# A change to a kernel

A Trainium2 kernel in Tile for eight cores. Each change is traced through the code before it is run; then its result is given, and at the end why.

## The inputs

From the reference program:

~~~python
D_MODEL = 1024
BATCH = 1
SEQ = 512
DEPTH = 1
CHUNK = 64
MIX_WIDTH = D_MODEL
POOL_WIDTH = MIX_WIDTH // 2
POOL_WINDOWS = (2, 4, 8, 16)
POOL_GROUPS = len(POOL_WINDOWS)
POOL_GROUP_DIM = POOL_WIDTH // POOL_GROUPS
ATTN_WIDTH = MIX_WIDTH - POOL_WIDTH
HEAD_DIM = 64
N_Q_HEADS = ATTN_WIDTH // HEAD_DIM
N_KV_HEADS = 2
GQA_GROUP = N_Q_HEADS // N_KV_HEADS
KV_WIDTH = N_KV_HEADS * HEAD_DIM
WINDOW = 128
WINDOW_CHUNKS = max(1, int(round(WINDOW / CHUNK)))
IN_WIDTH = POOL_WIDTH + ATTN_WIDTH + 2 * KV_WIDTH
PEER_HEADS = 8
PEER_NKEYS = 128
PEER_EXPERTS = PEER_NKEYS * PEER_NKEYS
PEER_TOPK = 16
PEER_QDIM = 256
PEER_HALF = PEER_QDIM // 2
PEER_TOKEN_BLOCK = 128
PLE_DIM = 256
LN_EPS = 1e-5
DEEPNORM_ALPHA = (2.0 * DEPTH) ** 0.25
DEEPNORM_BETA = (8.0 * DEPTH) ** -0.25
kernel_name = "hybrid_pool_swa_peer_deepnorm"
_drawn_inputs = setup_float32
def setup_float32(seed: int = 0) -> dict:
    key = jax.random.key(0)
    ks = jax.random.split(key, 24)
    f32 = jnp.float32
    D = D_MODEL
    nrm = lambda k, shape, sc: jax.random.normal(k, shape, f32) * sc
    return {
        "x": nrm(ks[0], (BATCH, SEQ, D), 1.0),
        "p": nrm(ks[1], (DEPTH, BATCH, SEQ, PLE_DIM), 1.0),
        "ln_in_g": 1.0 + nrm(ks[2], (D,), 0.02),
        "ln_in_b": nrm(ks[3], (D,), 0.02),
        "w_in": nrm(ks[4], (DEPTH, D, IN_WIDTH), D ** -0.5),
        "pool_w": nrm(ks[5], (DEPTH, POOL_GROUPS, POOL_GROUP_DIM, POOL_GROUP_DIM), POOL_GROUP_DIM ** -0.5),
        "pool_scale": 1.0 + nrm(ks[6], (DEPTH, POOL_WIDTH), 0.02),
        "attn_sinks": nrm(ks[7], (DEPTH, N_Q_HEADS), 0.5),
        "w_o": nrm(ks[8], (DEPTH, MIX_WIDTH, D), MIX_WIDTH ** -0.5 * DEEPNORM_BETA),
        "ln1_g": 1.0 + nrm(ks[9], (DEPTH, D), 0.02),
        "ln1_b": nrm(ks[10], (DEPTH, D), 0.02),
        "peer_wq": nrm(ks[11], (DEPTH, D, PEER_HEADS * PEER_QDIM), D ** -0.5),
        "peer_subkeys": nrm(ks[12], (DEPTH, PEER_HEADS, 2, PEER_NKEYS, PEER_HALF), PEER_HALF ** -0.5),
        "peer_u": nrm(ks[13], (DEPTH, PEER_EXPERTS, D), D ** -0.5),
        "peer_v": nrm(ks[14], (DEPTH, PEER_EXPERTS, D), DEEPNORM_BETA),
        "ple_w": nrm(ks[15], (DEPTH, PLE_DIM, D), PLE_DIM ** -0.5 * DEEPNORM_BETA),
        "ple_gate_w": nrm(ks[16], (DEPTH, D, D), D ** -0.5),
        "ple_gate_b": nrm(ks[17], (DEPTH, D), 0.01),
        "ln2_g": 1.0 + nrm(ks[18], (DEPTH, D), 0.02),
        "ln2_b": nrm(ks[19], (DEPTH, D), 0.02),
    }
def setup_float32(seed=0):
    import zlib
    import numpy as np
    out = dict(_drawn_inputs(seed))
    spreads = {}
    factors = {'pool_scale': 2.742,
     'attn_sinks': 18.644,
     'ple_gate_b': 57.938,
     'ln2_g': 8.472,
     'ln2_b': 8.285}
    for name, (base, spread) in spreads.items():
        noise = np.random.default_rng([zlib.crc32(name.encode()), seed]).standard_normal(out[name].shape)
        drawn = base * np.exp(spread * noise) if base else spread * noise
        out[name] = __import__('jax').numpy.asarray(drawn.astype(out[name].dtype))
    for name, factor in factors.items():
        out[name] = (out[name] * factor).astype(out[name].dtype)
    return out
def setup_inputs():
    return {k: jnp.asarray(v).astype(jnp.bfloat16) for k, v in setup_float32(0).items()}
~~~

## The kernel

This version passes the check below. Lines that stand in the diff are not repeated here, as marked.

~~~python
import ml_dtypes
import numpy as np
import concourse.bass as bass
from concourse import mybir
BF = mybir.dt.bfloat16
F32 = mybir.dt.float32
I32 = mybir.dt.int32
OP = mybir.AluOpType
AF = mybir.ActivationFunctionType
AX = mybir.AxisListType
CORES = ("core_a", "core_b", "hbm")
ALPHA = 2.0 ** 0.25
EPS = 1e-5
NC8 = 8
T = 64
D = 1024
CH = 4
TC = T // CH
def input_shard_spec():
    return {
        "p": (None, None, CORES, None),
        "peer_u": (None, CORES, None),
        "peer_v": (None, CORES, None),
    }
def _cands():
    c = [(0, j) for j in range(16)]
    c += [(i, j) for i in range(1, 4) for j in range(8)]
    c += [(i, j) for i in range(4, 8) for j in range(3)]
    c += [(i, 0) for i in range(8, 16)]
    return c
def _percore_consts():
    out = np.zeros((NC8, 128, 4 * 64 + 4 * 128), np.float32)
    q = np.arange(64)
    for c in range(NC8):
        for gi, w in enumerate((2, 4, 8, 16)):
            M = np.zeros((128, 64), np.float32)
            for t in range(64):
                gt = c * 64 + t
                cnt = min(gt + 1, w)
                for b in range(w):
                    if gt - b < 0:
                        continue
                    s = t - b
                    M[s if s >= 0 else 128 + s, t] += 1.0 / cnt
                M[t, t] -= 1.0
            out[c, :, gi * 64:(gi + 1) * 64] = M
        for j in range(4):
            for h2 in range(2):
                slope = 2.0 ** (-(2 * j + h2 + 1))
                own = -slope * np.abs(q[:, None] - np.arange(64)[None, :])
                halo = -slope * np.abs(q[:, None] - (np.arange(64)[None, :] - 64))
                if c == 0:
                    halo[:] = -1e30
                b0 = 256 + j * 128
                out[c, h2 * 64:(h2 + 1) * 64, b0:b0 + 64] = own
                out[c, h2 * 64:(h2 + 1) * 64, b0 + 64:b0 + 128] = halo
    return out.astype(ml_dtypes.bfloat16)
def kernel(tc, ins, outs):
    nc = tc.nc
    out = outs[0]
    bf = ml_dtypes.bfloat16
    selw = np.zeros((128, 135), np.float32)
    for r in range(NC8):
        for t in range(TC):
            selw[r * TC + t, 8 * t + 7] = 1.0
# ... lines 66 to 72 stand in the diff
    ci = np.broadcast_to(ci[None], (128, 256 + NCAND)).astype(np.int32)
    k_pc = nc.inline_tensor(_percore_consts(), name="k_pc")
    k_b = nc.inline_tensor(cb.astype(bf), name="k_b")
    k_f = nc.inline_tensor(np.ascontiguousarray(cf), name="k_f")
    k_i = nc.inline_tensor(np.ascontiguousarray(ci), name="k_i")
    groups = [list(range(8))]
    def bc(ap, axis, n):
        a = ap.unsqueeze(axis)
        shp = list(a.shape)
        shp[axis] = n
        return a.broadcast_to(shp)
    with (
        tc.sbuf_pool(name="sb", bufs=1) as sb,
        tc.psum_pool(name="mmp", bufs=3) as mmp,
        tc.psum_pool(name="bgp", bufs=3) as bgp,
        tc.psum_pool(name="trp", bufs=2) as trp,
    ):
        def st(shape, dt, name, tag=None):
            return sb.tile(shape, dt, name=name, tag=tag or name)
        def mm(shape=(128, 512), dt=F32):
            return mmp.tile(list(shape), dt, name="mm", tag="mm")
        def big(shape=(128, 512), dt=F32):
            return bgp.tile(list(shape), dt, name="big", tag="big")
        def tr(shape, dt):
            return trp.tile(list(shape), dt, name="tr", tag="tr")
        pid = nc.sync.partition_id()
# ... lines 99 to 120 stand in the diff
        snk = st([128, 4], BF, "snk")
# ... lines 122 to 136 stand in the diff
        wo = ins["w_o"][0]
        nc.sync.dma_start(out=w_o[:, 0:4, :], in_=wo[0:512, :].rearrange("(k p) n -> p k n", p=128))
# ... lines 139 to 146 stand in the diff
        fo = [st([128, NC8, 128], BF, f"fo{c}") for c in range(CH)]
        with tc.collective(replica_groups=groups, shared_outs=[h1a[:], *[g[:] for g in gr], *[r[:] for r in rr], *[f[:] for f in fo]], sems=1 + 3 * CH) as cc, tc.manual_schedule():
            sems = cc.sems
            def exchange(dst, src, sem, **kw):
                inc = cc.remote_dma_broadcast_einops(dst, src, remote_sem=sem, **kw)
                cc.wait_inc(sem, inc, acquire=[dst])
            def after(inst, first):
                tc.add_manual_dep(inst.ins, first.ins.name, mybir.DependencyInfo(mybir.DependencyClass.Sync, mybir.DependencyReason.DATA), reason="hold the load")
# ... lines 155 to 161 stand in the diff
                nc.vector.tensor_scalar(rstd[:], mv[:, 1:2], EPS, None, OP.add)
                nc.gpsimd.tensor_tensor(rstd[:], rstd[:], mhalf[0:npart, :], OP.pow)
# ... lines 164 to 178 stand in the diff
                ps = tr([128, 4, 128], F32)
                for k in range(4):
                    kk = hf * 4 + k
# ... lines 182 to 188 stand in the diff
            hres = st([64, D], F32, "hres", "B1")
            nc.gpsimd.tensor_tensor(hres[:], y0[0:64, :], bcs["ln_in_g"][:], OP.mult)
            nc.gpsimd.tensor_tensor(hres[:], hres[:], bcs["ln_in_b"][:], OP.add)
            uv = ins["peer_u"][0].rearrange("(a p) d -> p a d", p=128)
            uraw = [st([128, 4, D], BF, f"uraw{i}", f"A{i}") for i in range(4)]
            for i in range(2):
                nc.sync.dma_start(out=uraw[i][:], in_=uv[:, 4 * i:4 * i + 4, :])
            skr = st([128, 16, 128], BF, "skr", "S2")
            nc.sync.dma_start(out=skr[:], in_=ins["peer_subkeys"][0].rearrange("h p n d -> n (h p) d"))
            kps = mm((128, 128))
            for k in range(8):
                nc.tensor.matmul(kps[:], w_in[:, k, 1024:1152], hT[:, k, :], start=(k == 0), stop=(k == 7))
            qps = big((128, 4, 64))
            for j in range(4):
                for k in range(8):
                    nc.tensor.matmul(qps[:, j, :], w_in[:, k, 512 + j * 128:640 + j * 128], hT[:, k, 0:64], start=(k == 0), stop=(k == 7))
            kT = st([128, 2, 128], BF, "kT")
            for g in range(2):
                nc.scalar.copy(kT[0:64, g, :], kps[64 * g:64 * g + 64, :])
                nc.vector.tensor_copy(kT[64:128, g, :], kps[64 * g:64 * g + 64, :])
            qTa = st([128, 4, 64], BF, "qTa")
            nc.scalar.mul(qTa[:], qps[:], 0.125)
            vps2 = mm((128, 128))
# ... lines 212 to 229 stand in the diff
            sd = st([128, 4], F32, "sd")
            nc.vector.tensor_tensor(sd[:], snk[:], mx[:], OP.subtract)
            es = st([128, 4], F32, "es")
# ... lines 233 to 239 stand in the diff
            den = st([128, 4], F32, "den")
            nc.vector.tensor_tensor(den[:], esum[:], es[:], OP.add)
            rec = st([128, 4], F32, "rec")
            nc.vector.reciprocal(rec[:], den[:])
            pr = st([128, 4, 128], BF, "pr", "qT0")
            nc.vector.tensor_tensor(pr[:], ee[:], bc(rec[:], 2, 128), OP.mult)
            mixT = st([128, 8, 64], BF, "mixT", "B0")
            prps = tr([128, 4, 128], BF)
            for j in range(4):
                nc.tensor.transpose(prps[:, j, :], pr[:, j, :], idb)
            prT = st([128, 4, 128], BF, "prT", "qT1")
            nc.vector.tensor_copy(prT[:], prps[:])
            dps = mm((128, 4, 64))
            for g in range(4):
                nc.tensor.matmul(dps[:, g, :], usb[:, g * 128:(g + 1) * 128], pm[:, g, :], start=True, stop=True)
            dT = st([128, 4, 64], BF, "dT")
            nc.scalar.copy(dT[:], dps[:])
            ops = big((128, 4, 64))
            for g in range(2):
                for h2 in range(2):
                    nc.tensor.matmul(ops[64 * h2:64 * h2 + 64, 2 * g:2 * g + 2, :], vsb[:, 64 * g:64 * g + 64], prT[:, 2 * g:2 * g + 2, 64 * h2:64 * h2 + 64], start=True, stop=True)
            yps = mm((128, 4, 64))
            for g in range(4):
# ... lines 263 to 313 stand in the diff
            iotE = st([128, 128, TC], BF, "iotE")
            nc.gpsimd.iota(iotE[:], pattern=[[1, 128], [0, TC]], base=0, channel_multiplier=0, allow_small_or_imprecise_dtypes=True)
            wqv = ins["peer_wq"][0].rearrange("(k p) (hh h c) -> p k hh h c", p=128, hh=2, h=4)
            wqa = st([128, 8, 2, 256], BF, "wqa", "B0")
            wqb = st([128, 3, 8, 2, 256], BF, "wqb", "B1")
            wq = [wqa[:], wqb[:, 0], wqb[:, 1], wqb[:, 2]]
            for h in range(4):
# ... lines 321 to 335 stand in the diff
                for k in range(8):
                    nc.tensor.transpose(ps[:, k, :], skr[:, q4 * 8 + k, :], idb)
                if q4:
# ... lines 339 to 344 stand in the diff
                for k in range(8):
                    nc.tensor.matmul(ps[:].rearrange("p (r t) -> p r t", r=8), uraw[a // 4][:, a % 4, k * 128:(k + 1) * 128], h1a[:, :, k, :], start=(k == 0), stop=(k == 7))
                nc.scalar.activation(ga[:, a], ps[:].rearrange("p (r c t) -> p c r t", r=8, c=CH), AF.Gelu)
            sE = st([128, 4, 2, 128], F32, "sE", "SE")
            s2 = st([128, 4, 2, 128], F32, "s2", "S2")
            v16 = st([128, 4, 2, 16], F32, "v16")
            def scores(h4):
                ps = mm((128, 4, 64))
                for m in range(4):
                    for k in range(8):
                        nc.tensor.matmul(ps[:, m, :], wq[h4][:, k, m // 2, (m % 2) * 128:(m % 2) * 128 + 128], h1T[:, k, :], start=(k == 0), stop=(k == 7))
                qT = st([128, 4, 64], F32, f"qT{h4}", f"qT{h4 % 2}")
                nc.scalar.copy(qT[:], ps[:])
                return qT
            def scores2(h4, qT):
                ss = mm((128, 2, 128))
                for hh in range(2):
                    for p_ in range(2):
                        nc.tensor.matmul(ss[hh * 64:hh * 64 + 64, p_, :], qT[:, hh * 2 + p_, :], skT[:, (hh * 4 + h4) * 2 + p_, :], start=True, stop=True)
# ... lines 364 to 370 stand in the diff
            q_ = scores(0)
            q2_ = scores(1)
            scores2(0, q_)
            u_stage(2)
            scores2(1, q2_)
            q_ = scores(2)
            q2_ = scores(3)
            scores2(2, q_)
            u_stage(3)
            scores2(3, q2_)
            vt2 = st([128, 4, D], BF, "vt2", "B0")
            nc.sync.dma_start(out=vt2[:], in_=vv[:, 8:12, :])
            late = st([128, 12288], BF, "late", "B1")
            vt3 = late[:, 0:4096].rearrange("p (a d) -> p a d", a=4)
            nc.sync.dma_start(out=vt3, in_=vv[:, 12:16, :])
            oh = late[:, 4096:12288].rearrange("p (b s i t) -> p b s i t", b=2, s=2, t=TC)
            def vrows(a):
                return vt01[:, a] if a < 8 else (vt2[:, a - 8] if a < 12 else vt3[:, a - 12])
            gwv = ins["ple_gate_w"][0].rearrange("(k p) n -> p k n", p=128)
            gw = []
# ... lines 391 to 399 stand in the diff
            va = v16[:, :, 0, :]
            vb = v16[:, :, 1, :]
            nc.vector.tensor_tensor(cmb[:, :, 0:16], vb, va[:, :, 0:1].broadcast_to([128, 4, 16]), OP.add)
            nc.vector.tensor_tensor(cmb[:, :, 16:40].rearrange("p h (i j) -> p h i j", i=3), bc(vb[:, :, 0:8], 2, 3), bc(va[:, :, 1:4], 3, 8), OP.add)
            nc.vector.tensor_tensor(cmb[:, :, 40:52].rearrange("p h (i j) -> p h i j", i=4), bc(vb[:, :, 0:3], 2, 4), bc(va[:, :, 4:8], 3, 3), OP.add)
# ... lines 405 to 422 stand in the diff
            nc.vector.tensor_scalar(cij_i[:, 1, :], cflat, 15, None, OP.bitwise_and)
# ... lines 424 to 443 stand in the diff
                    sl = slice(64 * hh, 64 * hh + 64)
# ... lines 445 to 454 stand in the diff
                tsl = slice(c * TC, c * TC + TC)
                nc.vector.tensor_tensor(oa, iotE[:], bc(prs[:, 0, tsl], 1, 128), OP.is_equal)
                nc.vector.tensor_tensor(ob, iotE[:], bc(prs[:, 1, tsl], 1, 128), OP.is_equal)
                nc.vector.tensor_tensor(ob, ob, bc(prs[:, 2, tsl], 1, 128), OP.mult)
            def g_build(c):
                oa = oh[:, c % 2, 0]
                ob = oh[:, c % 2, 1]
                gsd = st([128, 128, TC], BF, f"gsd{c}", f"gsd{c % 2}")
                for q4 in range(TC // 4):
                    ps = mm((128, 4, 128))
                    for tt in range(4):
                        t_ = q4 * 4 + tt
                        nc.tensor.matmul(ps[:, tt, :], ob[:, :, t_], oa[:, :, t_], start=True, stop=True)
# ... lines 468 to 484 stand in the diff
            onehots(3)
            plw = st([128, 2, D], BF, "plw", "A2")
            u_stage(13)
            g_build(3)
            u_stage(14)
            u_stage(15)
            nc.sync.dma_start(out=plw[:], in_=ins["ple_w"][0].rearrange("(k p) n -> p k n", p=128))
            def ga_mult(c):
                for a4 in range(4):
                    gsl = ga[:, a4 * 4:a4 * 4 + 4, c]
                    nc.vector.tensor_tensor(gsl, gsl, gr[c][:].rearrange("p r a t -> p a r t")[:, a4 * 4:a4 * 4 + 4], OP.mult)
            pT = st([128, 2, 64], BF, "pT")
            pps = tr([128, 2, 64], BF)
            for k in range(2):
                nc.tensor.transpose(pps[:, k, :], ptok[:, k * 128:(k + 1) * 128], idb[0:64, 0:64])
            nc.vector.tensor_scalar(pT[:], pps[:], 0.5, None, OP.mult)
            ga_mult(0)
            fin = st([64, D], F32, "fin", "S2")
            sg = st([64, D], F32, "sg", "SE")
            for hf in range(2):
# ... lines 505 to 513 stand in the diff
                nc.vector.scalar_tensor_tensor(sg[:, sl], sg[:, sl], 1.0, pp[:], OP.add, OP.mult)
                nc.vector.scalar_tensor_tensor(fin[:, sl], h1r[:, sl], ALPHA, sg[:, sl], OP.mult, OP.add)
            fin2 = st([128, CH, 128], F32, "fin2")
            for c in range(CH):
                nc.sync.dma_start(out=fin2[:, c, :], in_=fin[c * TC:c * TC + TC, :].rearrange("t (u n) -> t u n", u=8))
            gb2 = st([128, 2, 128], BF, "gb2")
            for n, nm in enumerate(("ln2_g", "ln2_b")):
# ... lines 521 to 528 stand in the diff
                    nc.tensor.matmul(ps[:], ga[:, a, c].rearrange("p r t -> p (r t)"), vrows(a)[:, sl], start=(a == 0), stop=(a == 15))
                return ps
            def fsum(c):
                fp = mm((128, 128))
# ... lines 533 to 560 stand in the diff
                rs = st([128, D], BF, f"rs{c}", f"eq{c % 2}")
                ps = v_half(c, 0)
                nc.scalar.copy(rs[:, 0:512], ps[:])
                if c + 1 < CH:
# ... lines 565 to 573 stand in the diff
~~~

## The check

Each version is built for the chip and then run in the instruction-level simulator with its race detector on. The run must end, and the outputs must be finite and agree with the reference within bounds. A version can fail by a data race, a semaphore race, a deadlock, NaN or inf, wrong values, a read of memory that it has not written, or a refusal by the build. The simulator fills memory that was never written with NaN and refuses most reads of bytes that still belong to an earlier tile. Tile gives a tile its slot at its first write; tiles of one tag take their slots in the order in which the code first writes them, while other ready work may be reordered; a deadlock over slots is found when the kernel is built.

## Change 1, to the kernel above

~~~diff
--- before.py
+++ after.py
@@ -66,7 +66,8 @@
     eye = np.eye(128, dtype=np.float32)
     cb = np.concatenate([eye, selw, np.broadcast_to(np.repeat(np.arange(16), 16)[None], (128, 256))], axis=1)
     pi = np.arange(128)
-    cf = np.concatenate([eye, (pi[:, None] // 8 == pi[None, :] // 8) * 0.125], axis=1).astype(np.float32)
+    grp = (pi[:, None] // 8 == pi[None, :] // 8) / float(D)
+    cf = np.concatenate([eye, grp, -grp, ALPHA * eye[:, 0:64]], axis=1).astype(np.float32)
     cands = _cands()
     NCAND = len(cands)
     ci = np.concatenate([np.tile(np.arange(128), 2), [16 * i + j for i, j in cands]])
@@ -99,22 +100,33 @@
         xt = st([128, D], BF, "xt", "X")
         x2 = ins["x"][0]
         nc.sync.dma_start(out=xt[0:64, :], in_=x2[bass.ds(pid * 64, 64), :])
-        nc.sync.dma_start(out=xt[64:128, :], in_=x2[bass.ds(((pid + 7) % 8) * 64, 64), :])
+        pid_a = nc.scalar.partition_id()
+        nc.scalar.dma_start(out=xt[64:128, :], in_=x2[bass.ds(((pid_a + 7) % 8) * 64, 64), :])
         w_in = st([128, 8, 1280], BF, "w_in", "C0")
         wi = ins["w_in"][0].rearrange("(k p) n -> p k n", p=128)
         nc.sync.dma_start(out=w_in[:, :, 512:1280], in_=wi[:, :, 512:1280])
+        pc = st([128, 768], BF, "pc")
+        nc.sync.dma_start(out=pc[:], in_=k_pc[bass.ds(pid, 1), :, :].squeeze(0))
+        pm = pc[:, 0:256].rearrange("p (g t) -> p g t", g=4)
+        abias = pc[:, 256:768].rearrange("p (j k) -> p j k", j=4)
         nc.sync.dma_start(out=w_in[:, :, 0:512], in_=wi[:, :, 0:512])
+        bcs = {}
+        for nm, src in [("ln_in_g", ins["ln_in_g"][:]), ("ln_in_b", ins["ln_in_b"][:])]:
+            t_ = st([64, D], BF, "bc_" + nm, "bc" + nm[-2:])
+            nc.sync.dma_start(out=t_[:], in_=src.partition_broadcast(64))
+            bcs[nm] = t_
         vrow = st([36, 128], BF, "vrow")
         vsrc = [(ins["ln_in_g"][:], 8), (ins["ln_in_b"][:], 8), (ins["ln1_g"][0], 8), (ins["ln1_b"][0], 8), (ins["pool_scale"][0], 4)]
         for n, (src, cnt) in enumerate(vsrc):
-            eng = nc.scalar if n < 3 else nc.gpsimd
-            eng.dma_start(out=vrow[8 * n:8 * n + cnt, :], in_=src.rearrange("(a p) -> a p", p=128))
+            nc.gpsimd.dma_start(out=vrow[8 * n:8 * n + cnt, :], in_=src.rearrange("(a p) -> a p", p=128))
         kb = st([128, 128 + 135 + 256], BF, "kb")
         nc.scalar.dma_start(out=kb[:], in_=k_b[:, :])
-        kf = st([128, 256], F32, "kf")
+        kf = st([128, 448], F32, "kf")
         nc.scalar.dma_start(out=kf[:], in_=k_f[:, :])
         idf = kf[:, 0:128]
         grp8 = kf[:, 128:256]
+        ngrp8 = kf[:, 256:384]
+        aeye = kf[0:64, 384:448]
         idb = kb[:, 0:128]
         selw_t = kb[:, 128:263]
         iot16 = kb[:, 263:].rearrange("p (i k) -> p i k", i=16)
@@ -122,15 +134,6 @@
         sk2 = ins["attn_sinks"][0].rearrange("(m g) -> g m", g=2)
         nc.gpsimd.dma_start(out=snk[0:64, :], in_=sk2[0:1, :].squeeze(0).partition_broadcast(64))
         nc.gpsimd.dma_start(out=snk[64:128, :], in_=sk2[1:2, :].squeeze(0).partition_broadcast(64))
-        bcs = {}
-        for nm, src in [("ln_in_g", ins["ln_in_g"][:]), ("ln_in_b", ins["ln_in_b"][:])]:
-            t_ = st([64, D], BF, "bc_" + nm, "bc" + nm[-2:])
-            nc.gpsimd.dma_start(out=t_[:], in_=src.partition_broadcast(64))
-            bcs[nm] = t_
-        pc = st([128, 768], BF, "pc")
-        nc.sync.dma_start(out=pc[:], in_=k_pc[bass.ds(pid, 1), :, :].squeeze(0))
-        pm = pc[:, 0:256].rearrange("p (g t) -> p g t", g=4)
-        abias = pc[:, 256:768].rearrange("p (j k) -> p j k", j=4)
         pw = st([128, 4, 128], BF, "pw")
         nc.sync.dma_start(out=pw[:], in_=ins["pool_w"][0].rearrange("g c d -> c g d"))
         w_o = st([128, 8, D], BF, "w_o", "C1")
@@ -139,8 +142,10 @@
         nc.sync.dma_start(out=w_o[:, 4:8, :], in_=wo[512:1024, :].rearrange("(k p) n -> p k n", p=128))
         mhalf = st([128, 1], F32, "mhalf")
         nc.vector.memset(mhalf[:], -0.5)
-        ones1 = st([1, 64], BF, "ones1")
-        nc.vector.memset(ones1[:], 1.0)
+        one1 = st([1, 130], F32, "one1")
+        nc.vector.memset(one1[:, 0:128], 1.0)
+        nc.vector.memset(one1[:, 128:129], 0.0)
+        nc.vector.memset(one1[:, 129:130], EPS)
         h1a = st([128, NC8, 8, T], BF, "h1a")
         gr = [st([128, NC8, 16, TC], BF, f"gr{c}") for c in range(CH)]
         rr = [st([128, D], BF, f"rr{c}") for c in range(CH)]
@@ -155,7 +160,7 @@
             def ln_stats(halves, npart, name):
                 stats = st([npart, 2, 6], F32, name + "_st")
                 for i, s in enumerate(halves):
-                    nc.vector.bn_stats(stats[:, i, :], s() if callable(s) else s)
+                    nc.vector.bn_stats(stats[:, i, :], s)
                 mv = st([npart, 2], F32, name + "_mv")
                 nc.vector.bn_aggr(mv[:], stats[:])
                 rstd = st([npart, 1], F32, name + "_rs")
@@ -164,15 +169,15 @@
                 nmr = st([npart, 1], F32, name + "_nm")
                 nc.vector.scalar_tensor_tensor(nmr[:], mv[:, 0:1], -1.0, rstd[:], OP.mult, OP.mult)
                 return mv, rstd, nmr
-            def normalize(y, src, mv, rstd, nmr):
-                nc.scalar.activation(y[:, 512:1024], src[:, 512:1024], AF.Identity, scale=rstd[:], bias=nmr[:])
-                nc.vector.tensor_scalar(y[:, 0:512], src[:, 0:512], mv[:, 0:1], rstd[:], OP.subtract, OP.mult)
+            def normalize(y, lo, hi, mv, rstd, nmr):
+                nc.scalar.activation(y[:, 512:1024], hi, AF.Identity, scale=rstd[:], bias=nmr[:])
+                nc.vector.tensor_scalar(y[:, 0:512], lo, mv[:, 0:1], rstd[:], OP.subtract, OP.mult)
             mv, rstd, nmr = ln_stats([xt[:, 0:512], xt[:, 512:1024]], 128, "ln0")
             vps = tr([128, 36], BF)
             nc.tensor.transpose(vps[:], vrow[:], idb[0:36, 0:36])
             vec = st([128, 36], F32, "vec")
             y0 = st([128, D], F32, "y0", "A3")
-            normalize(y0, xt, mv, rstd, nmr)
+            normalize(y0, xt[:, 0:512], xt[:, 512:1024], mv, rstd, nmr)
             nc.vector.tensor_copy(vec[:], vps[:])
             hT = st([128, 8, 128], BF, "hT", "eq1")
             for hf in range(2):
@@ -182,7 +187,7 @@
                     nc.tensor.transpose(ps[:, k, :], y0[:, kk * 128:(kk + 1) * 128], idf)
                 for k in range(4):
                     kk = hf * 4 + k
-                    if k % 2 == 0:
+                    if hf == 0:
                         nc.vector.tensor_scalar(hT[:, kk, :], ps[:, k, :], vec[:, kk:kk + 1], vec[:, 8 + kk:9 + kk], OP.mult, OP.add)
                     else:
                         nc.scalar.activation(hT[:, kk, :], ps[:, k, :], AF.Identity, scale=vec[:, kk:kk + 1], bias=vec[:, 8 + kk:9 + kk])
@@ -212,18 +217,21 @@
             for k in range(8):
                 nc.tensor.matmul(vps2[:], hT[:, k, :], w_in[:, k, 1152:1280], start=(k == 0), stop=(k == 7))
             sps = mm((128, 4, 128))
+            nc.tensor.matmul(sps[:], idb, abias, start=True, stop=False)
             for j in range(4):
-                nc.tensor.matmul(sps[0:64, j, :], qTa[0:64, j, :], kT[0:64, j // 2, :], start=True, stop=True)
-                nc.tensor.matmul(sps[64:128, j, :], qTa[64:128, j, :], kT[64:128, j // 2, :], start=True, stop=True)
+                for h2 in range(2):
+                    hs = slice(64 * h2, 64 * h2 + 64)
+                    nc.tensor.matmul(sps[hs, j, :], qTa[hs, j, :], kT[hs, j // 2, :], start=False, stop=(j == 3 and h2 == 1))
             vsb = st([128, 128], BF, "vsb")
             nc.scalar.copy(vsb[:], vps2[:])
             ups = big()
             for k in range(8):
                 nc.tensor.matmul(ups[:], hT[:, k, :], w_in[:, k, 0:512], start=(k == 0), stop=(k == 7))
-            ssb = st([128, 4, 128], F32, "ssb", "eq0")
-            nc.vector.tensor_tensor(ssb[:], sps[:], abias, OP.add)
+            wps = [big((64, 512)), big((64, 512))]
+            for hf in range(2):
+                nc.tensor.matmul(wps[hf][:], aeye, hres[:, hf * 512:hf * 512 + 512], start=True, stop=False)
             mx = st([128, 4], F32, "mx")
-            nc.vector.tensor_reduce(mx[:], ssb[:], AX.X, OP.max)
+            nc.vector.tensor_reduce(mx[:], sps[:], AX.X, OP.max)
             nc.vector.tensor_tensor(mx[:], mx[:], snk[:], OP.max)
             nmx = st([128, 4], F32, "nmx")
             nc.vector.tensor_scalar(nmx[:], mx[:], -1.0, None, OP.mult)
@@ -233,7 +241,7 @@
             ee = st([128, 4, 128], BF, "ee")
             esum = st([128, 4], F32, "esum")
             for j in range(4):
-                nc.scalar.activation(ee[:, j, :], ssb[:, j, :], AF.Exp, bias=nmx[:, j:j + 1], accum_out=esum[:, j:j + 1])
+                nc.scalar.activation(ee[:, j, :], sps[:, j, :], AF.Exp, bias=nmx[:, j:j + 1], accum_out=esum[:, j:j + 1])
             nc.scalar.activation(es[:], sd[:], AF.Exp)
             usb = st([128, 512], BF, "usb")
             nc.scalar.copy(usb[:], ups[:])
@@ -263,51 +271,48 @@
                 nc.tensor.matmul(yps[:, g, :], pw[:, g, :], dT[:, g, :], start=True, stop=True)
             nc.scalar.copy(mixT[:, 4:8, :], ops[:])
             nc.vector.tensor_tensor(mixT[:, 0:4, :], yps[:], bc(vec[:, 32:36], 2, 64), OP.mult)
-            r1 = hres
-            wps = [big((64, 512)), big((64, 512))]
             for kh in (1, 0):
                 for hf in range(2):
                     for k in range(4 * kh, 4 * kh + 4):
-                        nc.tensor.matmul(wps[hf][:], mixT[:, k, :], w_o[:, k, hf * 512:hf * 512 + 512], start=(k == 4), stop=(k == 3))
-            def r1_half(hf):
-                sl = slice(hf * 512, hf * 512 + 512)
-                nc.vector.scalar_tensor_tensor(r1[:, sl], hres[:, sl], ALPHA, wps[hf][:], OP.mult, OP.add)
-                return r1[:, sl]
+                        nc.tensor.matmul(wps[hf][:], mixT[:, k, :], w_o[:, k, hf * 512:hf * 512 + 512], start=False, stop=(k == 3))
             for nm, src in [("ln1_g", ins["ln1_g"][0]), ("ln1_b", ins["ln1_b"][0])]:
                 t_ = st([64, D], BF, "bc_" + nm, "bc" + nm[-2:])
                 nc.sync.dma_start(out=t_[:], in_=src.partition_broadcast(64))
                 bcs[nm] = t_
-            ki = st([128, 256 + NCAND], I32, "ki")
-            nc.sync.dma_start(out=ki[:], in_=k_i[:, :])
-            ptok = st([64, 256], BF, "ptok")
-            nc.sync.dma_start(out=ptok[:], in_=ins["p"][0, 0])
-            gb = st([1, D], BF, "gb", "X")
-            nc.sync.dma_start(out=gb[:], in_=ins["ple_gate_b"][:, :])
-            def u_transpose(a, eng):
-                ps = tr([128, 8, 128], BF)
+            nc.sync.dma_start(out=uraw[2][:], in_=uv[:, 8:12, :])
+            def u_transpose(a, eng, pool=None, evac=True):
+                ps = (pool or tr)([128, 8, 128], BF)
                 for k in range(8):
                     nc.tensor.transpose(ps[:, k, :], uraw[a // 4][:, a % 4, k * 128:(k + 1) * 128], idb)
                 dst = uraw[a // 4][:, a % 4, :]
                 src = ps[:].rearrange("p k e -> p (k e)")
-                if eng is nc.scalar:
-                    nc.scalar.copy(dst, src)
-                else:
-                    nc.vector.tensor_copy(dst, src)
-            u_transpose(0, nc.scalar)
-            mv1, rs1, nm1 = ln_stats([lambda: r1_half(0), lambda: r1_half(1)], 64, "ln1")
+                def ev():
+                    if eng is nc.scalar:
+                        nc.scalar.copy(dst, src)
+                    else:
+                        nc.vector.tensor_copy(dst, src)
+                if not evac:
+                    return ev
+                ev()
+            u_transpose(0, nc.scalar, mm)
+            u_transpose(1, nc.scalar, mm)
+            ev2 = u_transpose(2, nc.vector, mm, evac=False)
+            mv1, rs1, nm1 = ln_stats([wps[0][:], wps[1][:]], 64, "ln1")
             h1T = st([128, 8, T], BF, "h1T")
             y1 = st([64, D], F32, "y1", "C0")
-            normalize(y1, r1, mv1, rs1, nm1)
-            ps = tr([128, 8, 64], F32)
-            for kk in (4, 5, 6, 7, 0, 1, 2, 3):
-                nc.tensor.transpose(ps[:, kk, :], y1[:, kk * 128:(kk + 1) * 128], kf[0:64, 0:64])
-            for kk in (4, 5, 6, 7, 0, 1, 2, 3):
-                if kk % 2 == 0:
-                    nc.vector.tensor_scalar(h1T[:, kk, :], ps[:, kk, :], vec[:, 16 + kk:17 + kk], vec[:, 24 + kk:25 + kk], OP.mult, OP.add)
-                else:
-                    nc.scalar.activation(h1T[:, kk, :], ps[:, kk, :], AF.Identity, scale=vec[:, 16 + kk:17 + kk], bias=vec[:, 24 + kk:25 + kk])
+            normalize(y1, wps[0][:], wps[1][:], mv1, rs1, nm1)
+            tl = st([128, 4, 64], F32, "tl", "eq0")
+            ph = tr([128, 4, 64], F32)
+            for k in range(4):
+                nc.tensor.transpose(ph[:, k, :], y1[:, (4 + k) * 128:(5 + k) * 128], kf[0:64, 0:64])
+            pl = tr([128, 4, 64], F32)
+            for k in range(4):
+                nc.tensor.transpose(pl[:, k, :], y1[:, k * 128:(k + 1) * 128], kf[0:64, 0:64])
+            for k in range(4, 8):
+                hold = nc.scalar.activation(h1T[:, k, :], ph[:, k - 4, :], AF.Identity, scale=vec[:, 16 + k:17 + k], bias=vec[:, 24 + k:25 + k])
+            nc.vector.tensor_tensor(tl[:], pl[:], bc(vec[:, 16:20], 2, 64), OP.mult)
+            nc.vector.tensor_tensor(h1T[:, 0:4, :], tl[:], bc(vec[:, 24:28], 2, 64), OP.add)
             exchange(h1a[:], h1T[:], sems[0], repeat="R p k t -> S p R k t")
-            ag = cc.last_trigger
             h1r = st([64, D], F32, "h1r")
             nc.gpsimd.tensor_tensor(h1r[:], y1[:], bcs["ln1_g"][:], OP.mult)
             nc.gpsimd.tensor_tensor(h1r[:], h1r[:], bcs["ln1_b"][:], OP.add)
@@ -321,15 +326,21 @@
                 for hh in range(2):
                     ld = nc.sync.dma_start(out=wq[h][:, :, hh, :], in_=wqv[:, :, hh, h, :])
                     if h == 0 and hh == 0:
-                        after(ld, ag)
-            for i in range(2, 4):
-                nc.sync.dma_start(out=uraw[i][:], in_=uv[:, 4 * i:4 * i + 4, :])
+                        after(ld, hold)
+                if h == 0:
+                    ki = st([128, 256 + NCAND], I32, "ki")
+                    nc.sync.dma_start(out=ki[:], in_=k_i[:, :])
+            ptok = st([64, 256], BF, "ptok")
+            nc.sync.dma_start(out=ptok[:], in_=ins["p"][0, 0])
+            gb = st([64, D], BF, "gb", "bc_g")
+            nc.sync.dma_start(out=gb[:], in_=ins["ple_gate_b"][0].partition_broadcast(64))
+            nc.sync.dma_start(out=uraw[3][:], in_=uv[:, 12:16, :])
             vv = ins["peer_v"][0].rearrange("(a p) d -> p a d", p=128)
             vt01 = st([128, 8, D], BF, "vt01", "C0")
             nc.sync.dma_start(out=vt01[:, 0:4], in_=vv[:, 0:4, :])
             nc.sync.dma_start(out=vt01[:, 4:8], in_=vv[:, 4:8, :])
-            for a in range(1, 8):
-                u_transpose(a, nc.vector if a % 2 else nc.scalar)
+            ev2()
+            u_transpose(3, nc.scalar)
             skT = st([128, 16, 128], F32, "skT")
             for q4 in range(2):
                 ps = tr([128, 8, 128], BF)
@@ -339,6 +350,8 @@
                     nc.scalar.copy(skT[:, q4 * 8:q4 * 8 + 8, :], ps[:])
                 else:
                     nc.vector.tensor_copy(skT[:, q4 * 8:q4 * 8 + 8, :], ps[:])
+            for a in range(4, 12):
+                u_transpose(a, nc.vector if a % 2 else nc.scalar, mm if a % 2 else tr)
             ga = st([128, 16, CH, NC8, TC], BF, "ga", "C1")
             def u_stage(a):
                 ps = big()
@@ -364,7 +377,9 @@
                 nc.vector.scalar_tensor_tensor(sE[:, h4].bitcast(I32), ss[:].bitcast(I32), -128, ki[:, 0:256].rearrange("p (a n) -> p a n", a=2), OP.bitwise_and, OP.bitwise_or)
                 for p_ in range(2):
                     nc.vector.max(v16[:, h4, p_, 0:8], sE[:, h4, p_, :])
+                for p_ in range(2):
                     nc.vector.match_replace(s2[:, h4, p_, :], v16[:, h4, p_, 0:8], sE[:, h4, p_, :], -3.0e38)
+                for p_ in range(2):
                     nc.vector.max(v16[:, h4, p_, 8:16], s2[:, h4, p_, :])
             u_stage(0)
             u_stage(1)
@@ -391,9 +406,7 @@
             for i in range(2):
                 t_ = st([128, 4, D], BF, f"gw{i}", f"A{i}")
                 gw.append(t_)
-            u_transpose(8, nc.scalar)
             u_stage(4)
-            u_transpose(9, nc.scalar)
             u_stage(5)
             cmb = st([128, 4, NCAND], F32, "cmb")
             cm2 = st([128, 4, NCAND], F32, "cm2")
@@ -405,18 +418,20 @@
             nc.vector.tensor_tensor(cmb[:, :, 52:60], va[:, :, 8:16], vb[:, :, 0:1].broadcast_to([128, 4, 8]), OP.add)
             nc.vector.scalar_tensor_tensor(cmb[:].bitcast(I32), cmb[:].bitcast(I32), -256, bc(ki[:, 256:256 + NCAND], 1, 4), OP.bitwise_and, OP.bitwise_or)
             c16 = st([128, 4, 16], F32, "c16")
+            sid_i = st([128, 128], I32, "sid_i")
+            sid = st([128, 4, 2, 16], BF, "sid")
+            nc.vector.tensor_scalar(sid_i[:], v16[:].rearrange("p a b c -> p (a b c)").bitcast(I32), 127, None, OP.bitwise_and)
             for h4 in range(4):
                 nc.vector.max(c16[:, h4, 0:8], cmb[:, h4, :])
+            for h4 in range(4):
                 nc.vector.match_replace(cm2[:, h4, :], c16[:, h4, 0:8], cmb[:, h4, :], -3.0e38)
+            for h4 in range(4):
                 nc.vector.max(c16[:, h4, 8:16], cm2[:, h4, :])
+            nc.vector.tensor_copy(sid[:].rearrange("p a b c -> p (a b c)"), sid_i[:])
             cd = st([128, 4, 16], F32, "cd")
             nc.vector.tensor_tensor(cd[:], c16[:], c16[:, :, 0:1].broadcast_to([128, 4, 16]), OP.subtract)
             ge = st([128, 4, 16], F32, "ge")
             nc.scalar.activation(ge[:], cd[:], AF.Exp)
-            sid_i = st([128, 128], I32, "sid_i")
-            nc.vector.tensor_scalar(sid_i[:], v16[:].rearrange("p a b c -> p (a b c)").bitcast(I32), 127, None, OP.bitwise_and)
-            sid = st([128, 4, 2, 16], BF, "sid")
-            nc.vector.tensor_copy(sid[:].rearrange("p a b c -> p (a b c)"), sid_i[:])
             cij_i = st([128, 2, 64], I32, "cij_i")
             cflat = c16[:].rearrange("p a b -> p (a b)").bitcast(I32)
             nc.vector.tensor_scalar(cij_i[:, 0, :], cflat, 255, 4, OP.bitwise_and, OP.logical_shift_right)
@@ -424,20 +439,27 @@
             cij = st([128, 2, 4, 16], BF, "cij")
             nc.vector.tensor_copy(cij[:].rearrange("p s a b -> p (s a b)"), cij_i[:].rearrange("p s a -> p (s a)"))
             tri = st([128, 3, 4, 16], BF, "tri")
+            eqs = [st([128, 4, 16, 16], BF, f"eq{s_}") for s_ in range(2)]
             for s_ in range(2):
-                eq = st([128, 4, 16, 16], BF, f"eq{s_}")
-                nc.vector.tensor_tensor(eq[:], bc(cij[:, s_], 2, 16), bc(iot16, 1, 4), OP.is_equal)
-                nc.vector.tensor_tensor(eq[:], eq[:], bc(sid[:, :, s_, :], 3, 16), OP.mult)
-                for w in (8, 4, 2):
-                    nc.vector.tensor_tensor(eq[:, :, 0:w, :], eq[:, :, 0:w, :], eq[:, :, w:2 * w, :], OP.add)
-                nc.vector.tensor_tensor(tri[:, s_], eq[:, :, 0, :], eq[:, :, 1, :], OP.add)
+                nc.vector.tensor_tensor(eqs[s_][:], bc(cij[:, s_], 2, 16), bc(iot16, 1, 4), OP.is_equal)
+            for s_ in range(2):
+                nc.vector.tensor_tensor(eqs[s_][:], eqs[s_][:], bc(sid[:, :, s_, :], 3, 16), OP.mult)
+            for w in (8, 4, 2):
+                for s_ in range(2):
+                    nc.vector.tensor_tensor(eqs[s_][:, :, 0:w, :], eqs[s_][:, :, 0:w, :], eqs[s_][:, :, w:2 * w, :], OP.add)
+            for s_ in range(2):
+                nc.vector.tensor_tensor(tri[:, s_], eqs[s_][:, :, 0, :], eqs[s_][:, :, 1, :], OP.add)
             gs = st([128, 4], F32, "gs")
             nc.vector.tensor_reduce(gs[:], ge[:], AX.X, OP.add)
             gri = st([128, 4], F32, "gri")
             nc.vector.reciprocal(gri[:], gs[:])
             nc.vector.tensor_tensor(tri[:, 2], ge[:], bc(gri[:], 2, 16), OP.mult)
-            u_transpose(10, nc.scalar)
             u_stage(6)
+            u_transpose(12, nc.scalar)
+            u_stage(7)
+            for i in range(2):
+                nc.sync.dma_start(out=gw[i][:], in_=gwv[:, 4 * i:4 * i + 4, :])
+            u_transpose(13, nc.scalar)
             tps = tr([128, 3, 64], BF)
             for s_ in range(3):
                 for hh in range(2):
@@ -445,10 +467,6 @@
                     nc.tensor.transpose(tps[sl, s_, :], tri[sl, s_].rearrange("p a b -> p (a b)"), idb[sl, sl])
             prs = st([128, 3, 64], BF, "prs")
             nc.vector.tensor_copy(prs[:], tps[:])
-            u_transpose(11, nc.scalar)
-            u_stage(7)
-            for i in range(2):
-                nc.sync.dma_start(out=gw[i][:], in_=gwv[:, 4 * i:4 * i + 4, :])
             def onehots(c):
                 oa = oh[:, c % 2, 0]
                 ob = oh[:, c % 2, 1]
@@ -468,17 +486,15 @@
                     nc.scalar.copy(gsd[:, :, q4 * 4:q4 * 4 + 4], ps[:].rearrange("p t a -> p a t"))
                 exchange(gr[c][:], gsd[:], sems[1 + c], rearrange="R p (S a) t -> S p R a t")
             onehots(0)
-            u_transpose(12, nc.scalar)
             u_stage(8)
-            u_transpose(13, nc.scalar)
+            u_transpose(14, nc.scalar)
             u_stage(9)
+            u_transpose(15, nc.scalar)
             g_build(0)
             onehots(1)
-            u_transpose(14, nc.scalar)
             u_stage(10)
             g_build(1)
             onehots(2)
-            u_transpose(15, nc.scalar)
             u_stage(11)
             u_stage(12)
             g_build(2)
@@ -505,9 +521,9 @@
                 sl = slice(hf * 512, hf * 512 + 512)
                 gp = mm((64, 512))
                 for k in range(8):
-                    nc.tensor.matmul(gp[:], h1T[:, k, :], gw[k // 4][:, k % 4, sl], start=(k == 0), stop=False)
-                nc.tensor.matmul(gp[:], ones1[:], gb[:, sl], start=False, stop=True)
-                nc.scalar.activation(sg[:, sl], gp[:], AF.Tanh, scale=0.5)
+                    nc.tensor.matmul(gp[:], h1T[:, k, :], gw[k // 4][:, k % 4, sl], start=(k == 0), stop=(k == 7))
+                nc.vector.tensor_tensor(sg[:, sl], gp[:], gb[:, sl], OP.add)
+                nc.scalar.activation(sg[:, sl], sg[:, sl], AF.Tanh, scale=0.5)
                 pp = big((64, 512))
                 for k in range(2):
                     nc.tensor.matmul(pp[:], pT[:, k, :], plw[:, k, sl], start=(k == 0), stop=(k == 1))
@@ -521,8 +537,9 @@
                 nc.sync.dma_start(out=gb2[:, n, :], in_=ins[nm][0].partition_broadcast(TC).rearrange("t (u n) -> t u n", u=8))
             state = {}
             def v_half(c, hf, mid=None):
-                sl = slice(hf * 512, hf * 512 + 512)
-                ps = big()
+                return v_cols(c, slice(hf * 512, hf * 512 + 512), mid)
+            def v_cols(c, sl, mid=None):
+                ps = big((128, sl.stop - sl.start))
                 for a in range(16):
                     if a == 8 and mid:
                         mid()
@@ -533,28 +550,25 @@
                 for u in range(8):
                     nc.tensor.matmul(fp[:], selw_t[:, 7 - u:135 - u], rr[c][:, u * 128:u * 128 + 128], start=(u == 0), stop=(u == 7))
                 w = st([128, 128], F32, f"w{c}", f"w{c % 2}")
-                nc.vector.tensor_tensor(w[:], fp[:], fin2[:, c, :], OP.add)
-                s6 = st([128, 6], F32, f"s6{c}", f"s6{c % 2}")
-                nc.vector.bn_stats(s6[:], w[:])
+                q = st([128, 128], F32, f"q{c}", f"q{c % 2}")
                 m2 = st([128, 2], F32, f"m2{c}", f"m2{c % 2}")
-                nc.vector.bn_aggr(m2[:], s6[:])
-                nc.vector.scalar_tensor_tensor(m2[:, 1:2], m2[:, 0:1], m2[:, 0:1], m2[:, 1:2], OP.mult, OP.add)
-                state[c] = (w, m2)
+                nc.vector.scalar_tensor_tensor(w[:], fp[:], 1.0, fin2[:, c, :], OP.mult, OP.add, accum_out=m2[:, 0:1])
+                nc.vector.scalar_tensor_tensor(q[:], w[:], 1.0, w[:], OP.mult, OP.mult, accum_out=m2[:, 1:2])
+                state[c] = (w, q, m2)
             def fnorm(c):
-                w, m2 = state[c]
-                gp = mm((128, 2))
-                nc.tensor.matmul(gp[:], grp8, m2[:], start=True, stop=True)
-                ms = st([128, 2], F32, f"ms{c}", f"ms{c % 2}")
+                w, q, m2 = state[c]
+                gp = mm((128, 3))
+                nc.tensor.matmul(gp[:, 0:2], one1[:, 0:128], one1[:, 128:130], start=True, stop=False)
+                nc.tensor.matmul(gp[:, 0:2], grp8, m2[:], start=False, stop=True)
+                nc.tensor.matmul(gp[:, 2:3], ngrp8, m2[:, 0:1], start=True, stop=True)
+                ms = st([128, 3], F32, f"ms{c}", f"ms{c % 2}")
                 nc.vector.tensor_copy(ms[:], gp[:])
-                mq = st([128, 1], F32, f"mq{c}", f"mq{c % 2}")
-                nc.vector.tensor_tensor(mq[:], ms[:, 0:1], ms[:, 0:1], OP.mult)
                 vr = st([128, 1], F32, f"vr{c}", f"vr{c % 2}")
-                nc.vector.scalar_tensor_tensor(vr[:], ms[:, 1:2], EPS, mq[:], OP.add, OP.subtract)
+                nc.vector.scalar_tensor_tensor(vr[:], ms[:, 0:1], ms[:, 2:3], ms[:, 1:2], OP.mult, OP.add)
                 nc.gpsimd.tensor_tensor(vr[:], vr[:], mhalf[:], OP.pow)
-                nc.vector.tensor_scalar(w[:], w[:], ms[:, 0:1], vr[:], OP.subtract, OP.mult)
-                nc.vector.tensor_tensor(w[:], w[:], gb2[:, 0, :], OP.mult)
+                nc.vector.scalar_tensor_tensor(q[:], w[:], ms[:, 0:1], gb2[:, 0, :], OP.subtract, OP.mult)
                 ob_ = st([128, 128], BF, f"ob{c}", f"ob{c % 2}")
-                nc.vector.tensor_tensor(ob_[:], w[:], gb2[:, 1, :], OP.add)
+                nc.vector.scalar_tensor_tensor(ob_[:], q[:], vr[:], gb2[:, 1, :], OP.mult, OP.add)
                 exchange(fo[c][:], ob_[:], sems[1 + 2 * CH + c], repeat="R p n -> S p R n")
                 nc.sync.dma_start(out=out[0].rearrange("(r c t) (u n) -> c (t u) r n", r=8, c=CH, u=8)[c], in_=fo[c][:])
             for c in range(CH):
@@ -565,9 +579,13 @@
                     ga_mult(c + 1)
                 if c:
                     fsum(c - 1)
-                ps = v_half(c, 1, (lambda: fnorm(c - 1)) if c else None)
-                nc.scalar.copy(rs[:, 512:768], ps[:, 0:256])
-                nc.vector.tensor_copy(rs[:, 768:1024], ps[:, 256:512])
+                if c + 1 < CH:
+                    ps = v_half(c, 1, (lambda: fnorm(c - 1)) if c else None)
+                    nc.scalar.copy(rs[:, 512:1024], ps[:])
+                else:
+                    for qr in (2, 3):
+                        ps = v_cols(c, slice(qr * 256, qr * 256 + 256), (lambda: fnorm(c - 1)) if qr == 2 else None)
+                        (nc.scalar.copy if qr == 2 else nc.vector.tensor_copy)(rs[:, qr * 256:qr * 256 + 256], ps[:])
                 exchange(rr[c][:], rs[:], sems[1 + CH + c], rearrange="R (S t) f -> S (R t) f")
             fsum(CH - 1)
             fnorm(CH - 1)
~~~

### Trace

**Step 1. Hunks in order.**
- Constants: `cf` becomes eye, `grp` (1/1024), `-grp` and `ALPHA*eye[:, 0:64]`, 448 columns in all.
- Loads: the halo half of `xt` goes to the scalar queue with `pid_a`. `bcs` moves to sync and, with `pc`, earlier, and all `vrow` loads go to gpsimd. `kf` becomes [128,448].
- `ones1` becomes `one1` [1,130] F32.
- `ln_stats` and `normalize` take the halves as operands.
- Attention: `abias` enters `sps` by matmul, and `ssb` is gone. `wps` is seeded with ALPHA*hres.
- LN1 reads `wps` in PSUM. u_transposes 0 to 2 use `mm`, with the evacuation of 2 deferred. `ph`/`pl` use `tr`; `tl` uses tag eq0.
- `hold` replaces `ag`. `ki`, `ptok`, `gb` and uraw[2]/[3] loads move; `gb` is [64,D] in tag bc_g.
- The top-k and eq loops are interleaved; u_transposes 4 to 15 are reordered.
- Gate bias is added on Vector. `v_cols` is added. `fsum`/`fnorm` use accum_out, `q0`/`q1` and a three-column `gp`.

**Step 2. Attention bias.** Does the seed survive? `matmul(sps[:], idb, abias, start=True, stop=False)` writes 128 partitions × 512 fp32, the whole bank, so every bit is set. The eight score matmuls use `start=False` and add. The Trainium skill's PSUM page states add-where-set. Both operands are bf16, and `pc` is loaded before. `mx` and Exp read `sps`, each after the last matmul. The values equal the old sum, with a finite -1e30 halo on core 0.

**Step 3. `wps`.** `aeye = kf[0:64, 384:448]` is ALPHA*I64: 128+128+128 = 384, which matches. K=64, M=64, N=512, one bank each. Then `start=False` for kh=1 and kh=0, stop at k==3. The slots of `big` (3) in write order are qps 0, ups 1, wps0 2, wps1 0 (after `qTa`) and ops 1 (after `usb`). Each release comes from work earlier in the code, so no cycle. `hres` is written by gpsimd before these matmuls; its tag B1 passes to `wqb` once they have read it.

**Step 4. `mm` slots and the deferred evacuation.** The order is kps 0, vps2 1, sps 2, dps 0, yps 1, u0 2, u1 0, u2 1. u2 waits for the `mixT` read of yps. `ev2()` is emitted before `u_transpose(5, ..., mm)`, and no other `mm` tile is first written between u2 and it. Does `ev2` overwrite rows still needed? The eight transposes of row 2 read `uraw[0][:, 2]` before the copy, which depends on them. Closed.

**Step 5. LN1.** In `normalize` ACT reads `wps[1]` and Vector reads `wps[0]`, different banks. Each Vector instruction has one PSUM tensor; mean and rstd are in SBUF. `ph` goes to k=4..7 with vec columns 20..23 and 28..31; `pl` uses 16:20 and 24:28 for k=0..3. All eight blocks of `h1T` are written before the exchange.

**Step 6. Moved loads.** `hold` is the k=7 activation, earlier than `ld`, so the edge points backwards in time. `gb` follows ln1_g in bc_g ("bc"+"_g"), whose reader is the `h1r` multiply, emitted earlier. `ki` precedes scores2. uraw[3] follows `y0` in A3, whose readers are done.

**Step 7. u order.** Transposes 0..11 precede u_stage(0); 12 and 13 come before `g_build(0)`, 14 and 15 around u_stage(9). u_stage(12) is later. gw0/gw1 are written after u_stage(7), the last reader of uraw[0]/[1]. The eq and top-k loops keep each producer before its reader.

**Step 8. Tail.** `grp8` of the sums gives the mean and E[x²]; `one1[:, 128:130]` adds (0, EPS). `ngrp8` gives -mean. vr = mean*(-mean) + E + EPS. Does the third `start=True` harm columns 0:2? It clears bits and not data, after their group has ended, and no later add touches them. `ob_` = (w-mean)*g*vr + b. `accum_out` is taken as a sum over the free axis; the Trainium skill does not name its operator for `scalar_tensor_tensor`. For c=3, `v_cols` covers 512:768 and 768:1024, so `rs` is complete.

**Step 9. Space.** Do the additions fit? Tags are now kf 1792 (was 1024), one1 544 (was 128), and q0+q1 1024 new. s6 and mq, 128 together, go. Growth is 768+416+1024-128 = 2080 bytes. Every `st` is printed, so the sum can be formed, each tile padded to 32 bytes per partition:
- A0..A3 32768, B0 8192, B1 24576, C0 20480, C1 16384: 102400.
- h1a 8192, gr 16384, rr 8192, fo 8192: 143360.
- skT 8192, gsd 8192, S2, SE, eq0+eq1, h1r, iotE, bc_g+bc_b at 4096 each: 184320.
- X, qT0+qT1, fin2 at 2048 each: 190464.
- kf 1792, pc 1536, ki 1280, kb 1056, pw, ee, usb, h1T at 1024 each: 200224.
- w 1024, q 1024, cmb+cm2 1920: 204192.
- kT, qTa, dT, ptok, v16, sid_i, cij_i, gb2, ob pair at 512 each: 208800.
- one1 544, tri 384, prs 384: 210112.
- vrow, vsb, sid, cij, pT at 256 each; c16, cd, ge 768: 212160.
- vec 160, ln0/ln1 320, seven softmax columns 224, snk, mhalf, gs, gri 128, m2/ms/vr 192: 213184.

The Trainium skill's SBUF page gives 224 KiB less 16 KiB of descriptor scratch, 208 KiB = 212992 bytes. The sum is 192 over. The version before stands at 211104, which is 1888 under. Without the padding of small tiles the sum would be near 212578 and would fit, so the margin rests on the padding and on the exact reserve.

**Step 10. Weighing.** Slot order and arithmetic close in steps 2 to 8, with the accumulator operator an open reading. The only count that fails is space: 213184 against 212992. It would be met at build on every schedule, ahead of anything in the run. The forecast is a refusal for lack of SBUF, with real doubt because the excess is only 192 bytes.

Verdict before the run: the build refuses it (chance of passing: 42 in 100).

### Result

The version was refused by the build.

~~~text
ValueError: Not enough space for pool "sb" with 208.1875 kb per partition, max_allocated=0 in MemoryType.SB. There was 207.8740234375 kb per partition left
Pool allocated at kernel.py:101
~~~

## Why change 1 failed

Another version passed the same check. Against the failing version:

~~~diff
--- before.py
+++ after.py
@@ -207,21 +207,21 @@
             for j in range(4):
                 for k in range(8):
                     nc.tensor.matmul(qps[:, j, :], w_in[:, k, 512 + j * 128:640 + j * 128], hT[:, k, 0:64], start=(k == 0), stop=(k == 7))
-            kT = st([128, 2, 128], BF, "kT")
+            kT = st([128, 2, 128], BF, "kT", "q0")
             for g in range(2):
                 nc.scalar.copy(kT[0:64, g, :], kps[64 * g:64 * g + 64, :])
                 nc.vector.tensor_copy(kT[64:128, g, :], kps[64 * g:64 * g + 64, :])
-            qTa = st([128, 4, 64], BF, "qTa")
+            qTa = st([128, 4, 64], BF, "qTa", "q1")
             nc.scalar.mul(qTa[:], qps[:], 0.125)
             vps2 = mm((128, 128))
             for k in range(8):
                 nc.tensor.matmul(vps2[:], hT[:, k, :], w_in[:, k, 1152:1280], start=(k == 0), stop=(k == 7))
             sps = mm((128, 4, 128))
-            nc.tensor.matmul(sps[:], idb, abias, start=True, stop=False)
             for j in range(4):
                 for h2 in range(2):
                     hs = slice(64 * h2, 64 * h2 + 64)
-                    nc.tensor.matmul(sps[hs, j, :], qTa[hs, j, :], kT[hs, j // 2, :], start=False, stop=(j == 3 and h2 == 1))
+                    nc.tensor.matmul(sps[hs, j, :], idb[:, hs], abias[:, j, :], start=True, stop=False)
+                    nc.tensor.matmul(sps[hs, j, :], qTa[hs, j, :], kT[hs, j // 2, :], start=False, stop=True)
             vsb = st([128, 128], BF, "vsb")
             nc.scalar.copy(vsb[:], vps2[:])
             ups = big()
@@ -243,7 +243,7 @@
             for j in range(4):
                 nc.scalar.activation(ee[:, j, :], sps[:, j, :], AF.Exp, bias=nmx[:, j:j + 1], accum_out=esum[:, j:j + 1])
             nc.scalar.activation(es[:], sd[:], AF.Exp)
-            usb = st([128, 512], BF, "usb")
+            usb = st([128, 512], BF, "usb", "w1")
             nc.scalar.copy(usb[:], ups[:])
             den = st([128, 4], F32, "den")
             nc.vector.tensor_tensor(den[:], esum[:], es[:], OP.add)
@@ -260,7 +260,7 @@
             dps = mm((128, 4, 64))
             for g in range(4):
                 nc.tensor.matmul(dps[:, g, :], usb[:, g * 128:(g + 1) * 128], pm[:, g, :], start=True, stop=True)
-            dT = st([128, 4, 64], BF, "dT")
+            dT = st([128, 4, 64], BF, "dT", "w0")
             nc.scalar.copy(dT[:], dps[:])
             ops = big((128, 4, 64))
             for g in range(2):
~~~

Pool `sb` has `bufs=1`, so each tag owns its largest tile for the whole kernel. The message's 208.1875 kb is 213184 bytes per partition; 207.8740234375 kb is 212863 bytes. The pool is 321 bytes too big.

Change 1 adds 2080 bytes: `kf = st([128, 448], F32, "kf")` grows by 768, `one1` replaces `ones1` and costs 544 padded instead of 128, and `q = st([128, 128], F32, f"q{c}", f"q{c % 2}")` adds two tags of 512. Dropping `s6` and `mq` returns only 128. Before the change the sum was 211104 and fitted by 1759.

The repair puts early tiles in late tags. `kT` and `qTa` fill `q0` and `q1` exactly and save 1024. `dT` fills `w0` and saves 512. `usb` needs 1024 bytes, so `w1` grows from 512 to 1024 and the net saving is 512. In all 2048 bytes go, leaving 211136, which is 1727 under. This is a real cure: the early readers are finished long before `fsum` writes those tags. The `abias` matmul rewrite in the same hunk saves no SBUF.

The deciding rule is one maximum-size slot per tag within the room left, with the tags read from the code and the room from the message; the SBUF page gives only about 208 KiB.

On a chip. The build refuses this version, so no program exists and nothing reaches a chip.

The trace in hindsight. Step 9 decided it, and its sum of 213184 bytes equals the message's 208.1875 kb exactly. Its limit is false: "208 KiB = 212992 bytes" should be 212863, since the message leaves 207.8740234375 kb. So "192 over" is 321, and "1888 under" is 1759. The page's figure is approximate, and what takes the other 129 bytes is not printed.

The growth of 2080 and the unpadded 212578 recount correctly; unpadded the pool would also fit under 212863. The result settles that the 32-byte padding counts and that the tile list was complete. Step 8's doubt about `accum_out` was not reached in this version; the passing version keeps that use. No second fault was named.

To carry over. When a change adds tags or widens tiles in a pool with `bufs=1` that is nearly full, sum the largest tile of each tag, padded to 32 bytes, and treat 208 KiB as an upper figure. When tiles share a tag to save space, count the tag at the larger size, as with `usb` in `w1`.
